# A change to a kernel

A Trainium2 kernel in raw Bass. Each change is traced through the code before it is run; then its result is given, and at the end why.

## The inputs

From the reference program:

~~~python
D_MODEL = 1024
BATCH = 1
SEQ = 512
DEPTH = 2
GRID_W = 64
CTX_LEN = 256
EPS = 1e-6
F_GROUPS = 4
F_GROUP_DIM = D_MODEL // 16
F_WIDTH = F_GROUPS * F_GROUP_DIM
M_HEADS = 4
M_HEAD_DIM = 3 * D_MODEL // 32
M_WIDTH = M_HEADS * M_HEAD_DIM
M_CHUNK = 64
K_CONV = 5
A_HEADS = 4
A_NOPE = 64
A_ROPE = 32
A_V = 3 * D_MODEL // 32
A_WIDTH = A_HEADS * A_V
Q_LORA = D_MODEL // 4
KV_LORA = D_MODEL // 8
Q_BLOCK = 128
ROPE_THETA = 10000.0
MLP_HIDDEN = 4 * D_MODEL
IN_WIDTHS = (F_WIDTH, M_WIDTH, M_WIDTH, M_WIDTH, M_WIDTH, 4 * M_HEADS, Q_LORA, KV_LORA, A_ROPE)
IN_WIDTH = F_WIDTH + 4 * M_WIDTH + 4 * M_HEADS + Q_LORA + KV_LORA + A_ROPE
MIX_WIDTH = F_WIDTH + M_WIDTH + A_WIDTH
HEAD_DIM = 64
A_Q_HEADS = 8
A_KV_HEADS = 2
B_GROUPS = ((128, 1), (512, 4), (2048, 16))
B_HEADS = 4
N_B = len(B_GROUPS)
D_FF = 4 * D_MODEL
A_Q_W = A_Q_HEADS * HEAD_DIM
A_KV_W = A_KV_HEADS * HEAD_DIM
B_W = B_HEADS * HEAD_DIM
IN_W = sum(IN_SIZES)
_drawn_inputs = setup_inputs
def setup_inputs(seed=0):
    out = dict(first_inputs(seed))
    for name, value in second_inputs(seed + 1).items():
        if name != "x":
            out[name + "_2"] = value
    return out
def setup_inputs(seed=0):
    import zlib
    import numpy as np
    out = dict(_drawn_inputs(seed))
    spreads = {}
    factors = {'g_norm1': 8.0,
     'g_norm2': 4.667,
     'g_mlstm': 8.0,
     'g_q_norm': 8.0,
     'g_kv_norm': 8.0,
     'g_final': 3.007,
     'g_mix_2': 4.308,
     'q_norm_a_2': 8.0,
     'k_norm_a_2': 8.0,
     'q_norm_b_2': 8.0,
     'k_norm_b_2': 8.0}
    for name, (base, spread) in spreads.items():
        noise = np.random.default_rng([zlib.crc32(name.encode()), seed]).standard_normal(out[name].shape)
        drawn = base * np.exp(spread * noise) if base else spread * noise
        out[name] = __import__('jax').numpy.asarray(drawn.astype(out[name].dtype))
    for name, factor in factors.items():
        out[name] = (out[name] * factor).astype(out[name].dtype)
    return out
~~~

## The kernel

This version passes the check below. Parts that the changes do not touch are left out, as marked.

~~~python
from contextlib import ExitStack, contextmanager
import concourse.bass as bass
from concourse import mybir
P = 128
D = 1024
KC = D // P
S = 512
C = 256
T_ALL = S + C
NT = S // P
NTC = T_ALL // P
EPS = 1e-6
MH, MD = 4, 96
NOPE, ROPE, AV = 64, 32, 96
# ... lines 15 to 18 left out
PAIR_COLS = 1024
QS, KS, VS = 96, 64, 96
HEADW = 2 * QS * 2 + KS + VS
PCOLS = 128
NEG = -1e30
# ... lines 24 to 30 stand in the diff
F32R = mybir.dt.float32r
ALU = mybir.AluOpType
ACT = mybir.ActivationFunctionType
AX = mybir.AxisListType
class Tally:
# ... lines 36 to 40 left out
        for i, per in self.frames:
# ... lines 42 to 44 left out
    def next(self, key, k=1):
        self.count[key] = self.count.get(key, 0) + k
        return self._value(key)
    def now(self, key, more=0):
        return self._value(key) + more
    @contextmanager
    def loop(self, n, name):
        where = (self.name, *self.path, name)
        per = self.per_pass.get(where, {})
        start = dict(self.count)
        tile = self.tile
        with self.e.Fori(0, n) as i:
            self.frames.append((i, per))
            self.path = (*self.path, name)
            yield i
            self.path = self.path[:-1]
            self.frames.pop()
        assert (self.tile - tile) % 2 == 0, where
        step = {k: v - start.get(k, 0) for k, v in self.count.items() if v != start.get(k, 0)}
        assert per in ({}, step), where
        self.per_pass[where] = step
        for k, v in step.items():
            self.count[k] += (n - 1) * v
def segments(n):
    return [(0, S)] if n == S else [(0, S), (S, n)]
def program(nc, io, per_pass):
    with ExitStack() as ctx:
        def sb(name, shape, dt=F32):
            return ctx.enter_context(nc.sbuf_tensor(name, shape, dt))
        def sem(name):
            return ctx.enter_context(nc.semaphore(name))
        x = sb("x", [P, KC, T_ALL])
        h_hi = sb("h_hi", [P, KC, T_ALL], F32R)
        h_lo = sb("h_lo", [P, KC, T_ALL], F32R)
        u_hi = sb("u_hi", [P, 4, T_ALL], F32R)
        u_lo = sb("u_lo", [P, 4, T_ALL], F32R)
        w_hi = [sb(f"w_hi{i}", [P, TILE], F32R) for i in range(2)]
        w_lo = [sb(f"w_lo{i}", [P, TILE], F32R) for i in range(2)]
        raw = [sb(f"raw{i}", [P, TILE]) for i in range(2)]
        arena = sb("arena", [P, ARENA])
        ident = sb("ident", [P, P])
# ... lines 86 to 91 stand in the diff
        eps = sb("eps", [P, 1])
        small = sb("small", [P, 80])
        pp = [ctx.enter_context(nc.psum_tensor(f"pair{i}", [P, PAIR_COLS], F32)) for i in range(4)]
        H32, U32 = h_hi[:].bitcast(F32), u_hi[:].bitcast(F32)
        def six(v):
            return v.rearrange("p a b -> p (a b)").rearrange("p (a b) -> p a b", b=S)
        u6_hi, u6_lo, U632 = six(u_hi[:]), six(u_lo[:]), six(U32)
        def area(off, *shape, parts=P):
            n = 1
            for s in shape:
                n *= s
            assert off + n <= ARENA, (off, shape)
            v = arena[0:parts, off:off + n]
            if len(shape) == 2:
                v = v.rearrange("p (a b) -> p a b", b=shape[1])
            if len(shape) == 3:
                v = v.rearrange("p (a b c) -> p a b c", b=shape[1], c=shape[2])
            return v
# ... lines 110 to 112 left out
        tile_used = sem("tile_used")
        job_act = sem("job_for_act")
        job_dve = sem("job_for_dve")
        pair_free = [sem(f"pair_free{i}") for i in range(4)]
        phase = sem("phase_done")
        phase_seen = sem("phase_seen")
# ... lines 119 to 121 left out
        const_in = {n: sem(f"const_in_{n}") for n in ("start", "fourier", "mla", "gqa", "dilated", "prm")}
        mod_in = [sem(f"mod_in{i}") for i in range(MOD_FIRST)]
        mod_used = sem("mod_used")
        act_dve = sem("act_dve")
        act_pool = sem("act_pool")
        act_pe = sem("act_pe")
        dve_act = sem("dve_act")
        dve_pe = sem("dve_pe")
# ... lines 130 to 149 left out
        x_in = sem("x_in")
        x_done = sem("x_chunk_final")
        h_ready = sem("h_chunk_ready")
        t_even = sem("x_scaled_even")
        mod_folded = sem("mod_folded")
        mod_first = [area(i * KC * 256, KC, 256) for i in range(MOD_FIRST)]
# ... lines 156 to 162 stand in the diff
        n_r = area(3 * T_ALL, T_ALL)
        n_t = [area((4 + i) * T_ALL, T_ALL) for i in range(2)]
        n_f = [area((6 + i) * T_ALL, T_ALL) for i in range(2)]
        m_r = [area((8 + i) * T_ALL, T_ALL) for i in range(2)]
# ... lines 167 to 187 left out
        W0 = D0 + 4 * T_ALL
        wgt = [[area(W0 + (d * 2 + i) * T_ALL, T_ALL) for i in range(2)] for d in range(2)]
        ce = [area(D0 + i * 772, 772, parts=MD) for i in range(2)]
        nms = [area(D0 + 2 * 772 + i * T_ALL, T_ALL, parts=36) for i in range(2)]
        HH0 = W0 + 8
        hh0 = area(HH0, NTC, MD)
        hh1 = area(HH0 + 576, NTC, MD)
# ... lines 195 to 200 stand in the diff
        a_acc = area(3840, T_ALL)
        a_r = area(4608, T_ALL)
        a_cos = area(5376, S, parts=96)
        a_sin = area(5888, S, parts=96)
        a_hw = area(6400, HEADW)
        a_qt = area(6944, T_ALL, parts=96)
        a_kt = area(7712, T_ALL, parts=96)
        a_t1 = area(8480, S, parts=96)
        a_t2 = area(8992, S, parts=96)
# ... lines 210 to 241 left out
        def head_units(n_q, q, k, v, scale, dv, chunks_ctx, p, pt, y):
            out = []
            for i in range(n_q):
                ctx_q = i >= NT
# ... lines 246 to 252 left out
        def pair_units(kind):
            out = []
            for u in range(2 * NT):
# ... lines 256 to 261 left out
                else:
# ... lines 263 to 266 left out
                    col = 128 * pr + 64 * hh
# ... lines 268 to 296 left out
        def decay_parts(j, d, ctx_q):
            cols, diag = spans(j, d, ctx_q)
            out = []
            for lo, hi in cols:
                if diag is None or not lo <= diag < hi:
                    out.append((negm_b[d], lo, hi))
                    continue
# ... lines 304 to 306 left out
                if diag + P < hi:
                    out.append((negm_b[d], diag + P, hi))
            return out
        S_PAIR = (1, 0, 1, 0, 1, 0)
# ... lines 311 to 324 stand in the diff
                    sp.wait_ge(w_lo_done, t.next(w_lo_done))
                    sp.dma_start(raw[slot][:], io["wt"][i * 2 + slot]).then_inc(raw_in[slot], 16)
            for slot in range(2):
                sp.wait_ge(raw_in[slot], 16 * (n_tiles // 2))
            sp.wait_ge(phase, N_PHASES * 4)
            sp.dma_start(io["out"], x[:, :, 0:S]).then_inc(out_done, 16)
            sp.wait_ge(out_done, 16)
        @block.tensor
        def _(pe):
            t = Tally(pe, "pe", per_pass)
            pe.sem_inc(tile_used, 2)
            pe.sem_inc(mod_used, MOD_FIRST)
            pe.sem_inc(pv_done, 2)
            def barrier():
                pe.drain().then_inc(phase, 1)
                pe.wait_ge(phase, t.next(phase, 4))
                pe.sem_inc(phase_seen, 1)
            def take_pair(p):
                pe.wait_ge(pair_free[p], t.next(pair_free[p]))
            def pair_read(p):
                pe.wait_ge(pair_free[p], t.now(pair_free[p], 1))
            def tile():
                slot = t.tile % 2
                t.tile += 1
                pe.wait_ge(w_lo_done, t.next("w_pe") + 2)
                return w_hi[slot], w_lo[slot]
            def passes(w, r):
                return ((w[0], r[0]), (w[0], r[1]), (w[1], r[0]))
            def feature_job(w, kc, rows, c0, m, width, rhs, n, p, signal, k_wait=None):
                take_pair(p)
                for k in range(kc):
                    if k_wait:
                        k_wait(k)
                    for i, (a, b) in enumerate(passes(w, rhs)):
                        for lo, hi in segments(n):
                            mm = pe.matmul(pp[p][0:m, lo:hi], a[0:rows, k * width + c0:k * width + c0 + m],
                                           b[0:rows, k, lo:hi], start=(k == 0 and i == 0),
                                           stop=(k == kc - 1 and i == 2))
                mm.then_inc(signal, 1)
            def plain_job(p, parts, signal):
                take_pair(p)
                for out, a, b, first, last in parts:
                    mm = pe.matmul(out, a, b, start=first, stop=last)
                mm.then_inc(signal, 1)
            U, H = (u_hi, u_lo), (h_hi, h_lo)
            def token_job(w, c0, m, width, toks, p, signal):
                take_pair(p)
                for at, tok in toks:
                    for k in range(KC):
                        for i, (a, b) in enumerate(passes(H, w)):
# ... lines 375 to 382 stand in the diff
                        out = pp[3][:, bass.ds(i * (4 * tiles) + (S + s * 4 + c * 2 + v), 3 - vectors)]
                        mm = pe.matmul(out, sums[:, v, c * P:(c + 1) * P], ones[:, 0:3 - vectors], start=True, stop=True)
# ... lines 385 to 403 stand in the diff
                plain_job(0, [(pp[0][:, a:b], ones[:], n_acc[:, a:b], True, True) for a, b in segments(n)], job_act)
            def h_wait(k):
                pe.wait_ge(h_ready, t.next(h_ready))
            def out_proj(kc, rows, n, tiles, per_tile, c_wide):
                j = 0
                for _ in range(tiles):
# ... lines 410 to 417 left out
            def mlp_group(n, layer, i, first_group):
# ... lines 419 to 428 left out
                if layer < 3:
                    for s in range(MOD_RING):
                        pe.wait_ge(mod_folded, t.next(mod_folded) + MOD_RING)
# ... lines 432 to 437 left out
            def fourier(n):
# ... lines 439 to 444 left out
                pe.wait_ge(const_in["fourier"], t.next("fourier", 16))
# ... lines 446 to 452 left out
                for c in range(2):
                    cols = [slice(c * 256 + a * P, c * 256 + (a + 1) * P) for a in range(2)]
                    parts = [(pp[c][:, 0:S], f_v[:, i, cols[a]], f_c[:, a, i, :], i + a == 0, i == NT - 1 and a == 1)
# ... lines 456 to 461 left out
            def mlstm(n):
                ctx_q = n > S
# ... lines 464 to 472 left out
                pe.wait_ge(dve_pe, t.next(dve_pe))
                for p, src in ((0, gi), (1, ga)):
                    take_pair(p)
                    for i in range(NTC):
                        mm = pe.transpose(pp[p][:, i * 36:(i + 1) * 36], src[:, i * P:(i + 1) * P], ident[0:36, 0:36])
                    mm.then_inc(job_dve if p == 0 else job_act, 1)
# ... lines 479 to 483 left out
                def turn_output():
                    pe.wait_ge(dve_pe, t.next(dve_pe))
                    take_pair(1)
                    for i in range(n // P):
                        mm = pe.transpose(pp[1][0:MD, i * P:(i + 1) * P], hh0[:, i, :], ident[:])
                    mm.then_inc(job_dve, 1)
                project()
                for h in range(MH):
                    for d in range(2):
                        pe.wait_ge(dve_pe, t.next(dve_pe))
                        plain_job(1 - d, [(pp[1 - d][:, a:b], ones[0:36, :], nms[d][:, a:b], True, True)
                                          for a, b in segments(T_ALL)], job_act)
                    if h + 1 < MH:
                        project()
                    if h:
# ... lines 499 to 504 stand in the diff
                        key = slice(258 + j * P, 258 + (j + 1) * P) if j < NT else slice((j - NT) * P, (j - NT + 1) * P)
                        parts = [(pp[p][:, 0:S], co[1][:, key], co[0][:, 258:258 + S], True, True)]
                        if j >= NT and ctx_q:
                            parts.append((pp[p][:, S:T_ALL], co[1][:, key], co[0][:, 0:C], True, True))
                        plain_job(p, parts, job_dve)
                    scores(0)
                    for j in range(NTC):
# ... lines 512 to 515 left out
                        for d in range(2):
                            pe.wait_ge(weighted, t.next(weighted))
                            for lo, hi in spans(j, d, ctx_q)[0]:
                                for at in range(lo, hi, P):
                                    i = at // P
                                    col = i * 97 if i < NT else S + (i - NT) * 97
                                    first = j == i == 0 or j == i == NT
                                    mm = pe.matmul(pp[2 + d][:, col:col + 97], wgt[d][j % 2][:, at:at + P],
                                                   va[:, j, h, :], start=first, stop=j == NTC - 1,
                                                   skip_group_check=True)
                            if d == 1:
                                mm.then_inc(pv_done, 1)
                turn_output()
                pe.wait_ge(dve_pe, t.next(dve_pe))
                out_proj(MH, MD, n, 2, 4, 512)
            def attend(units):
                m = len(units)
                for k in steps(units):
                    if k < m:
# ... lines 535 to 537 left out
                        for a, b, lo, hi in u["s"]:
                            mm = pe.matmul(pp[p][:, lo:hi], a, b, start=True, stop=True)
                        mm.then_inc(job_dve, 1)
                    if 0 <= k - 2 < m:
                        pe.wait_ge(probs_sb, t.next(probs_sb))
                    if 0 <= k - 1 < m:
                        u = units[k - 1]
                        pair_read((k - 1) % 2)
                        for c, _ in u["v"]:
                            mm = pe.transpose(pp[2][:, c:c + P], u["p"][:, c:c + P], ident[:])
                        mm.then_inc(probs_t, 1)
                    if 0 <= k - 3 < m:
                        u = units[k - 3]
                        pe.wait_ge(y_done, t.next(y_done))
                        if u["yt"]:
                            width, col = u["yt"]
                            if col == 0:
                                pe.wait_ge(yt_free, t.next(yt_free))
                            mm = pe.transpose(pp[3][0:width, S + col:S + col + P], u["y"][:, 0:width], ident[:])
                            if u["end"]:
                                mm.then_inc(job_act, 1)
                    if 0 <= k - 2 < m:
                        u = units[k - 2]
                        for i, (c, v) in enumerate(u["v"]):
                            mm = pe.matmul(pp[3][:, 0:u["dv"]], u["pt"][:, c:c + P], v,
# ... lines 563 to 644 left out
            def gates():
# ... lines 646 to 651 left out
                for _ in range(4):
                    w = tile()
                    for c in range(2):
                        take_pair(c)
                        for out, ks in ((0, range(4)), (S, range(4, 6))):
                            for k in ks:
                                for i, (a, b) in enumerate(passes(w, (u6_hi, u6_lo))):
                                    mm = pe.matmul(pp[c][:, out:out + S], a[:, k * 256 + c * P:k * 256 + (c + 1) * P],
# ... lines 660 to 687 left out
        def _(act):
            t = Tally(act, "act", per_pass)
            for p in range(4):
                act.sem_inc(pair_free[p], 1)
            def barrier():
                act.drain().then_inc(phase, 1)
                act.wait_ge(phase, t.next(phase, 4))
                act.sem_inc(phase_seen, 1)
            def finish(ins, *signals):
                ins.then_inc(own_act, 1)
                act.wait_ge(own_act, t.next(own_act))
                for s in signals:
                    act.sem_inc(s, 1)
            def split():
                slot = t.tile % 2
                t.tile += 1
                act.wait_ge(raw_in[slot], t.next(raw_in[slot], 16))
                act.wait_ge(tile_used, t.next("split"))
                act.activation(w_hi[slot][:], raw[slot][:], ACT.Copy).then_inc(w_hi_done, 1)
            def job(last=False):
                if last:
                    act.wait_ge(tile_used, t.now("split", 1))
                else:
                    act.wait_ge(job_act, t.next(job_act))
            def rsqrt_mean(out, psum, width, p, to=act_dve):
                finish(act.activation(out, psum, ACT.Ln, bias=eps[0:out.shape[0], 0:1], scale=1.0 / width),
                       *([pair_free[p]] if p is not None else []))
                act.activation(out, out, ACT.Exp, scale=-0.5).then_inc(to, 1)
            def load_mod(layer, slots, i, s):
                act.dma_start(slots[s].rearrange("p a b -> p (a b)"),
                              io["modw"][i * len(slots) + (layer * MODT + s)]).then_inc(mod_in[s], 16)
            def first_mod():
# ... lines 720 to 731 stand in the diff
                act.activation(n_sq[j % 2][:, 0:n], x[:, j, 0:n], ACT.Square).then_inc(act_dve, 1)
            def norm(n, which=None, fresh=False, early=None):
                if fresh:
                    for j in range(KC):
# ... lines 736 to 739 left out
                job()
                if which is None:
# ... lines 742 to 745 left out
                for j in range(KC):
# ... lines 747 to 750 left out
                    for s, (a, b) in enumerate(segments(n)):
                        ins = act.activation(h_hi[:, j, a:b], n_t[j % 2][:, a:b], ACT.Identity,
                                             bias=mod[:, 24 * which + j, s:s + 1], scale=gain[:, which, j, s:s + 1])
                    ins.then_inc(act_dve, 1)
# ... lines 755 to 796 left out
            def mlstm(n):
                ctx_q = n > S
# ... lines 799 to 810 left out
                for v in range(2):
                    split()
                    for i in range(3):
# ... lines 814 to 816 left out
                        act.activation(va[:, 2 * i:2 * i + 2, 2 * v:2 * v + 2, 0:MD], src, ACT.Copy)\
                           .then_inc(pair_free[p], 1)
                job()
                act.activation(emc.rearrange("p a b -> p (a b)"), pp[1][:, 0:NTC * 36], ACT.Exp).then_inc(pair_free[1], 1)
# ... lines 821 to 832 left out
                def output(h):
                    act.wait_ge(dve_act, t.next(dve_act))
                    act.activation(u_hi[0:MD, h, 0:n], yf[:, 0:n], ACT.Copy).then_inc(act_dve, 1)
                project()
                for h in range(MH):
# ... lines 838 to 846 left out
                    if h + 1 < MH:
                        project()
                    act.wait_ge(dve_act, t.next(dve_act))
                    if h:
                        output(h - 1)
# ... lines 852 to 857 stand in the diff
                            act.wait_ge(pool_act, t.next(pool_act))
                        else:
                            act.wait_ge(decay_free, free)
                        for d in range(2):
                            row = 32 * d + h
                            for src, lo, hi in decay_parts(j, d, ctx_q):
                                ins = act.activation(dec[d][j % 2][:, lo:hi], src[:, lo:hi], ACT.Exp,
                                                     bias=ac[:, j, row:row + 1])
                            ins.then_inc(act_dve, 1)
# ... lines 867 to 870 left out
            def attend(units, dest):
                m = len(units)
                for k in steps(units):
                    if 0 <= k - 4 < m and units[k - 4]["end"]:
                        job()
                        psum, hi, _, _ = dest(k - 4)
                        act.activation(hi, psum, ACT.Copy).then_inc(act_dve, 1)
                    if k < m:
# ... lines 879 to 881 left out
                        act.activation(u["p"][:, u["lo"]:u["hi"]], src[:, u["lo"]:u["hi"]], ACT.Exp,
                                       bias=nbc[:, k % 8:k % 8 + 1], scale=u["scale"],
                                       accum_out=rsc[:, k % 8:k % 8 + 1]).then_inc(pair_free[k % 2], 1)
# ... lines 885 to 889 left out
            def mla(n, layer):
                barrier()
                act.dma_start(arena[0:96, 5376:6400], io["mrope"]).then_inc(const_in["mla"], 16)
                act.dma_start(a_hw, io["headw"][layer * MH]).then_inc(head_w, 16)
# ... lines 894 to 936 left out
            def gqa():
                act.dma_start(arena[:, 0:B0], io["brope"][0]).then_inc(const_in["gqa"], 16)
                rope_chunks(1, 1, PKA, False)
                for i in range(2):
                    job(last=i == 1)
                    act.activation(g_va[:, 2 * i:2 * i + 2, :].rearrange("p a b -> p (a b)"), pp[i][:, 0:256], ACT.Copy)\
                       .then_inc(pair_free[i], 1)
# ... lines 944 to 946 left out
            def dilated():
                barrier()
                act.dma_start(arena[:, 0:B0], io["brope"][1]).then_inc(const_in["dilated"], 16)
                act.dma_start(d_mask.rearrange("p a b -> p (a b)"), io["mask"]).then_inc(const_in["dilated"], 16)
                for g in range(3):
                    split()
                    for i in range(2):
                        job(last=i == 1)
                        act.activation(d_v[:, g, 2 * i:2 * i + 2, :].rearrange("p a b -> p (a b)"), pp[i][:, 0:S],
                                       ACT.Copy).then_inc(pair_free[i], 1)
# ... lines 957 to 959 left out
            def gates():
# ... lines 961 to 968 left out
                for i in range(4):
                    split()
                    for c in range(2):
                        act.wait_ge(dve_act, t.next(dve_act))
                        act.activation(h_hi[:, 2 * i + c, 0:S], mx_f[2 * c], ACT.Copy).then_inc(act_dve, 1)
                barrier()
                for i in range(4):
                    split()
                    square(2 * i, S)
                    square(2 * i + 1, S)
# ... lines 979 to 985 stand in the diff
            for layer in range(2):
                n = T_ALL if layer == 0 else S
                norm(T_ALL, 0, fresh=layer == 0, early=fourier_constants)
                fourier(n)
# ... lines 990 to 1003 left out
        def _(dve):
            t = Tally(dve, "dve", per_pass)
            dve.sem_inc(w_lo_done, 2)
            dve.sem_inc(sq_free, 2)
            dve.sem_inc(decay_free, 2)
            dve.sem_inc(num_free, 1)
            dve.sem_inc(yt_free, 1)
            dve.sem_inc(rope_done, 2)
            dve.sem_inc(mod_folded, MOD_RING)
            def barrier():
                dve.drain().then_inc(phase, 1)
                dve.wait_ge(phase, t.next(phase, 4))
                dve.sem_inc(phase_seen, 1)
            def finish(ins, *signals):
                ins.then_inc(own_dve, 1)
                dve.wait_ge(own_dve, t.next(own_dve))
                for s in signals:
                    dve.sem_inc(s, 1)
            def split():
                slot = t.tile % 2
                t.tile += 1
                t.next("split")
                dve.wait_ge(w_hi_done, t.next(w_hi_done))
                dve.tensor_tensor(w_lo[slot][:], raw[slot][:], w_hi[slot][:].bitcast(F32), ALU.subtract)\
                   .then_inc(w_lo_done, 1)
            def job(last=False):
                if last:
                    dve.wait_ge(tile_used, t.now("split", 1))
                else:
                    dve.wait_ge(job_dve, t.next(job_dve))
            def heard(k=1):
                dve.wait_ge(act_dve, t.next(act_dve, k))
            def residual(j, n, p, which, squares=False):
                for s, (a, b) in enumerate(segments(n)):
                    ins = dve.scalar_tensor_tensor(x[:, j, a:b], pp[p][:, a:b], mod[:, 16 + 24 * which + j, s:s + 1],
                                                   x[:, j, a:b], ALU.mult, ALU.add)
                if not squares:
                    ins.then_inc(pair_free[p], 1)
# ... lines 1042 to 1047 left out
            def add_square(j, n):
                heard()
                if j == 0:
                    ins = dve.tensor_copy(n_acc[:, 0:n], n_sq[0][:, 0:n])
                else:
                    ins = dve.tensor_tensor(n_acc[:, 0:n], n_acc[:, 0:n], n_sq[j % 2][:, 0:n], ALU.add)
# ... lines 1054 to 1062 left out
            def fold(layer, s, w, sums, vectors, signal):
                dve.wait_ge(mod_in[s], t.next(mod_in[s], 16))
                dve.sem_inc(phase_seen, 1)
                for k in range(KC):
                    for v in range(vectors):
                        out, c = sums[:, v, :], cact[:, layer, k, v:v + 1]
                        if k == 0:
                            ins = dve.tensor_scalar(out, w[:, k, :], c, None, ALU.mult)
                        else:
                            ins = dve.scalar_tensor_tensor(out, w[:, k, :], c, out, ALU.mult, ALU.add)
                    finish(ins, *([signal] if k == KC - 1 else []))
            def first_mod():
                heard()
# ... lines 1076 to 1095 stand in the diff
                        if which == 0 and t.count.get("first", 0) == 0:
                            dve.sem_inc(x_done, 1)
                        add_square(j, n)
                    t.count["first"] = 1
                barrier()
                heard()
                if which is None:
                    for j in range(KC):
                        finish(dve.scalar_tensor_tensor(x[:, j, 0:n], x[:, j, 0:n], gfin[:, j:j + 1], n_r[:, 0:n],
                                                        ALU.mult, ALU.mult), x_done)
# ... lines 1106 to 1109 left out
                for j in range(KC):
# ... lines 1111 to 1114 left out
                    for s, (a, b) in enumerate(segments(n)):
                        ins = dve.tensor_scalar(n_f[j % 2][:, a:b], n_t[j % 2][:, a:b], gain[:, which, j, s:s + 1],
# ... lines 1117 to 1121 left out
            def mlp(n, layer):
                def ring_fold(s):
                    if layer < 3:
                        dve.wait_ge(mod_used, t.next(mod_used) + MOD_FIRST - MOD_RING)
                        fold(layer + 1, s, mod_ring[s], fold_ring[s], 2 if layer == 0 else 1, mod_folded)
                def group(last):
                    for half in range(2):
                        split()
                        for c in range(2):
# ... lines 1131 to 1134 left out
                            dve.tensor_tensor(u_lo[:, 2 * half + c, 0:n], m_f[c][:, 0:n], U32[:, 2 * half + c, 0:n],
                                              ALU.subtract).then_inc(hid_lo, 1)
                    for half in range(2):
                        split()
                        for c in range(4):
                            job(last=c == 3)
                            residual(4 * half + c, n, c % 2, 1, last and layer < 3)
                group(False)
                with t.loop(HID // GRP - 2, f"mlp{layer}"):
# ... lines 1144 to 1150 stand in the diff
                    job()
                    dve.tensor_copy(f_v[:, i, :], pp[i % 2][:, 0:512]).then_inc(pair_free[i % 2], 1)
                for c in range(2):
                    heard()
                    dve.tensor_tensor(u_lo[:, c, 0:n], pp[c][:, 0:n], U32[:, c, 0:n], ALU.subtract)\
                       .then_inc(pair_free[c], 1)
                out_proj(n, 1, 8)
            def mlstm(n):
                ctx_q = n > S
# ... lines 1160 to 1165 left out
                F, B_ = slice(0, 32), slice(32, 36)
                for src, dst in ((gx, gf), (gi, gp)):
# ... lines 1168 to 1170 left out
                    ins = dve.tensor_copy(dst[B_, C:T_ALL], src[B_, 0:S][:, ::-1])
# ... lines 1172 to 1178 left out
                for src, dst in ((gp, gi), (gb, ga), (gf, g_negm)):
# ... lines 1180 to 1182 left out
                    ins = dve.tensor_copy(dst[B_, 0:S], src[B_, C:T_ALL][:, ::-1])
                ins.then_inc(dve_pe, 1)
                split()
                job()
                dve.tensor_copy(ac.rearrange("p a b -> p (a b)"), pp[0][:, 0:NTC * 36]).then_inc(pair_free[0], 1)
# ... lines 1188 to 1192 left out
                def normalise(h):
                    groups = [(0, NT, 0)] + ([(NT, NTC, S)] if ctx_q else [])
                    for d in range(2):
# ... lines 1196 to 1199 left out
                        for lo, hi, at in groups:
                            ins = dve.tensor_copy(c_den[:, lo:hi], num(lo, hi, at)[:, :, 96])
# ... lines 1202 to 1206 left out
                        for lo, hi, at in groups:
                            ins = dve.tensor_tensor(out[:, lo:hi, :], num(lo, hi, at)[:, :, 0:96],
# ... lines 1209 to 1215 left out
                    dve.tensor_tensor(hh0[:, 0:nt, :], hh0[:, 0:nt, :],
                                      c_rr[:, 0:nt].unsqueeze(2).to_broadcast([P, nt, MD]), ALU.mult).then_inc(dve_pe, 1)
# ... lines 1218 to 1225 left out
                for h in range(MH):
                    for d in range(2):
                        row = 32 * d + h
                        dve.tensor_scalar(nms[d], g_negm, ident[0:36, row:row + 1], None, ALU.mult).then_inc(dve_pe, 1)
                    if h:
                        normalise(h - 1)
                    for a in range(2):
                        out = co[a][:, 0:770]
                        for k in range(5):
                            w = prm[0:MD, PCONV + (a * MH + h) * 5 + k:PCONV + (a * MH + h) * 5 + k + 1]
                            if k == 0:
                                ins = dve.tensor_scalar(out, pad[a][:, 0:770], w, None, ALU.mult)
                            else:
                                ins = dve.scalar_tensor_tensor(out, pad[a][:, k:k + 770], w, out, ALU.mult, ALU.add)
                            finish(ins, *([dve_act] if k == 4 else []))
                    for a in range(2):
                        dve.wait_ge(pool_dve, t.next(pool_dve))
                        finish(dve.reciprocal(ce[a][:, 0:770], ce[a][:, 0:770]))
                        finish(dve.scalar_tensor_tensor(co[a][:, 0:770], co[a][:, 0:770], MD ** -0.5 if a == 0 else 1.0,
                                                        ce[a][:, 0:770], ALU.mult, ALU.mult),
                               dve_pe, *([dve_act, dve_pool] if a else []))
                    if h + 1 < MH:
                        project()
                    if h:
                        output(h - 1)
# ... lines 1251 to 1256 stand in the diff
                        for d in range(2):
                            cols, _ = spans(j, d, ctx_q)
                            heard()
                            for lo, hi in cols:
                                ins = dve.tensor_tensor(wgt[d][j % 2][:, lo:hi], pp[S_PAIR[j]][:, lo:hi],
                                                        dec[d][j % 2][:, lo:hi], ALU.mult)
                            if d == 0:
                                ins.then_inc(weighted, 1)
                            else:
                                finish(ins, weighted, pair_free[S_PAIR[j]], decay_free)
# ... lines 1267 to 1270 left out
            def attend(units, dest):
                m = len(units)
                for k in steps(units):
                    if 0 <= k - 4 < m and units[k - 4]["end"]:
                        heard()
                        psum, _, hi32, lo = dest(k - 4)
                        dve.tensor_tensor(lo, psum, hi32, ALU.subtract).then_inc(yt_free, 1)
# ... lines 1278 to 1289 left out
                    if 0 <= k - 2 < m:
# ... lines 1291 to 1294 left out
                        dve.tensor_scalar(u["y"][:, u["y_col"]:u["y_col"] + u["dv"]], pp[3][:, 0:u["dv"]],
                                          rrc[:, c:c + 1], None, ALU.mult).then_inc(y_done, 1)
# ... lines 1297 to 1327 left out
            def rope_chunks(count, per_tile, dests):
                split()
                for i in range(count):
# ... lines 1331 to 1337 left out
                    dve.tensor_tensor(dests[i], r_tm[i % 2], r_r[i % 2], ALU.mult).then_inc(rope_done, 1)
# ... lines 1339 to 1351 left out
            def gates():
# ... lines 1353 to 1361 left out
                for i in range(4):
                    split()
                    for c in range(2):
# ... lines 1365 to 1367 left out
                        dve.tensor_tensor(a, pp[c][:, 0:S], gate[0][:, j, :], ALU.mult)
                        finish(dve.tensor_tensor(b, pp[c][:, S:2 * S], gate[1][:, j, :], ALU.mult), pair_free[c])
                        finish(dve.tensor_tensor(a, a, b, ALU.add), dve_act)
                        heard()
                        dve.tensor_tensor(h_lo[:, j, 0:S], a, H32[:, j, 0:S], ALU.subtract)
                barrier()
                for i in range(4):
                    split()
                    for c in range(2):
# ... lines 1377 to 1385 stand in the diff
                norm(T_ALL, 0, fresh=layer == 0)
                fourier(n)
                mlstm(n)
                mla(n)
# ... lines 1390 to 1401 left out
        def _(pool):
            t = Tally(pool, "pool", per_pass)
            pool.sem_inc(hid_full, 2)
            pool.sem_inc(hid_lo, 2)
            def barrier():
                pool.drain().then_inc(phase, 1)
                pool.wait_ge(phase, t.next(phase, 4))
                pool.sem_inc(phase_seen, 1)
            def norm(n):
                barrier()
                pool.wait_ge(act_pool, t.next(act_pool))
                for j in range(0, KC, 2):
                    if j:
                        pool.wait_ge(h_ready, t.next(h_ready, 2) - 1)
                    pool.tensor_tensor(n_t[0][:, 0:n], x[:, j, 0:n], n_r[:, 0:n], ALU.mult).then_inc(t_even, 1)
# ... lines 1417 to 1431 left out
            def mlstm(n):
                ctx_q = n > S
# ... lines 1434 to 1436 left out
                for a in range(2):
                    pool.memset(pad[a][:, 0:2], 0.0)
                    pool.memset(pad[a][:, 258:260], 0.0)
                    ins = pool.memset(pad[a][:, 772:774], 0.0)
                ins.then_inc(pool_dve, 1)
                for h in range(MH):
# ... lines 1443 to 1447 left out
                    for j in range(NTC):
# ... lines 1449 to 1451 left out
                        for d in range(2):
                            diag = spans(j, d, ctx_q)[1]
                            sign = 1 if d == 0 else -1
                            ins = pool.affine_select(out=dec[d][j % 2][:, diag:diag + P], in_=negm_b[d][:, diag:diag + P],
# ... lines 1456 to 1474 left out
            for layer in range(2, 4):
# ... lines 1476 to 1479 left out
                pool.wait_ge(const_in["dilated"], t.next("dilated", 32))
# ... lines 1481 to 1487 left out
def _w_tile(w, cols=None, rows=P):
    import numpy as np
    k = w.shape[0] // rows
    t = np.zeros((P, TILE), w.dtype)
    t[:rows, :k * w.shape[1]] = w.reshape(k, rows, -1).transpose(1, 0, 2).reshape(rows, -1)
    return t
# ... lines 1494 to 1501 left out
def _weights(a):
    import numpy as np
    tiles = []
    fw, mw = 256, MH * MD
    for l in range(2):
# ... lines 1507 to 1516 left out
        tiles.append(_w_tile(g))
        for v in range(2):
            tiles.append(_w_tile(w[:, v0 + 192 * v:v0 + 192 * (v + 1)]))
        qk = [_w_tile(np.concatenate([w[:, b + MD * h:b + MD * (h + 1)] for b in (q0, k0)], 1)) for h in range(MH)]
        tiles.append(qk[0])
# ... lines 1522 to 1527 stand in the diff
        tiles.append(_w_tile(w[:, cq0:cq0 + 256]))
        tiles.append(_w_tile(w[:, ckv0:ckv0 + 128]))
        kr = np.zeros((D, 192), w.dtype)
        kr[:, 64:96] = w[:, kr0:kr0 + 32]
        kr[:, 160:192] = w[:, kr0:kr0 + 32][:, _swap32()]
        tiles.append(_w_tile(kr))
        oa = o[fw + mw:]
        for c in range(2):
            tiles.append(_w_tile(oa[:, c * 512:(c + 1) * 512], rows=AV))
# ... lines 1537 to 1567 left out
def _constants():
# ... lines 1569 to 1580 left out
    parts = []
# ... lines 1582 to 1587 left out
    row, col = np.arange(S) // 64, np.arange(S) % 64
# ... lines 1589 to 1629 left out
    prm = np.zeros((4, P, PCOLS), f4)
    cv = np.zeros((4, P, KC, 2), f4)
    modw = np.zeros((4 * MODT, P, KC * 256), f4)
# ... lines 1633 to 1665 left out
    out.update(prm=prm, cv=np.ascontiguousarray(cv.transpose(1, 0, 2, 3).reshape(P, -1)), modw=modw, headw=headw)
    return out
_OUT = (P, KC, S)
def build(nc, arrays, per_pass):
    io = {k: nc.dram_tensor(f"in_{k}_dram", v.shape, F32, kind="ExternalInput").ap() for k, v in arrays.items()}
# ... lines 1671 to 1684 left out
~~~

## The check

Each version is built for the chip and then run in the instruction-level simulator with its race detector on. The run must end, and the outputs must be finite and agree with the reference within bounds. A version can fail by a data race, a semaphore race, a deadlock, NaN or inf, wrong values, a read of memory that it has not written, or a refusal by the build. The simulator fills memory that was never written with NaN and refuses most reads of bytes that still belong to an earlier tile. The race detector takes semaphore waits and drains, with what follows from them, as order. Queue order serves between TensorE's matmuls and transposes, except in the row-tile case below; on another engine it does not order a compute instruction's write after an earlier compute instruction's read, whatever the distance. It also counts as data races, when nothing orders them, two engines on one PSUM bank and 32-partition quadrant, reads included; two matmuls from different row tiles of one tiling mode into one bank and quadrant; and two Pool instructions in which different Q7 cores both read or both write the same 16 partitions, the cores being counted from each operand's start partition. A wait on an engine's compute instruction covers its earlier compute instructions. Most reads of SBUF or PSUM bytes last written under another tensor's name are refused, padding included.

## Change 1, to the kernel above

~~~diff
--- before.py
+++ after.py
@@ -24,7 +24,7 @@
 PB, PG1, PG2, PGQ, PGKV, PBI, PBF, PCONV, PGM = 0, 48, 56, 64, 66, 67, 68, 69, 109
 PQA, PKA, PQB = 64, 65, 66
 MODT = 24
-MOD_FIRST, MOD_RING = 6, 3
+MOD_FIRST, MOD_RING, MOD_UP = 6, 3, 12
 ARENA = 15360
 N_PHASES = 1 + 2 * 5 + 1 + 2 * 6 + 1
 F32 = mybir.dt.float32
@@ -86,6 +86,8 @@
         ones = sb("ones", [P, P])
         prm = sb("prm", [P, PCOLS])
         cact = sb("cact", [P, 4, KC, 2])
+        c_hi = sb("c_hi", [P, KC, 2], F32R)
+        c_lo = sb("c_lo", [P, KC, 2], F32R)
         mod = sb("mod", [P, 48, 2])
         gain = sb("gain", [P, 2, KC, 2])
         gfin = sb("gfin", [P, KC])
@@ -156,7 +158,7 @@
         mod_ring = [area(12 * T_ALL + i * KC * 256, KC, 256) for i in range(MOD_RING)]
         cvec = area(MOD_FIRST * KC * 256, 4, KC, 2)
         cexp = area(MOD_FIRST * KC * 256 + 4 * KC * 2, 4, KC, 2)
-        fold_first = [area(MOD_FIRST * KC * 256 + 8 * KC * 2 + i * S, 2, 256) for i in range(MOD_FIRST // 2)]
+        rows_first = [area(MOD_FIRST * KC * 256 + 8 * KC * 2 + i * 1024, 1024, parts=2) for i in range(2)]
         fold_ring = [area(4 * T_ALL + i * S, 2, 256) for i in range(MOD_RING)]
         n_sq = [area(i * T_ALL, T_ALL) for i in range(2)]
         n_acc = area(2 * T_ALL, T_ALL)
@@ -195,6 +197,7 @@
         hsq = area(HH0 + 1152, NTC, MD)
         yf = area(HH0 + 1728, T_ALL, parts=MD)
         og = area(OG0, T_ALL, parts=MD)
+        rows_late = area(W0 + 4 * T_ALL, 256)
         a_cq = area(0, 2, T_ALL)
         a_ckv = area(1536, T_ALL)
         a_sq = area(2304, 2, T_ALL)
@@ -311,14 +314,12 @@
         @block.sync
         def _(sp):
             t = Tally(sp, "sp", per_pass)
-            sp.dma_start(x[:].rearrange("p a b -> p (a b)"), io["xt"]).then_inc(x_in, 16)
-            with t.loop(MODT // MOD_FIRST, "mod") as i:
-                for s in range(MOD_FIRST):
-                    used = t.next(mod_used)
-                    if s % 2 == 0:
-                        sp.wait_ge(mod_used, used)
-                        sp.dma_start(mod_first[s].rearrange("p a b -> p (a b)"), io["modw"][i * MOD_FIRST + s])\
-                          .then_inc(mod_in[s], 16)
+            for ti in range(0, MOD_UP, 2):
+                sp.wait_ge(mod_used, ti + 1)
+                sp.dma_start(mod_first[ti % MOD_FIRST].rearrange("p a b -> p (a b)"), io["modw"][ti])\
+                  .then_inc(mod_in[ti % MOD_FIRST], 16)
+                if ti == 4:
+                    sp.dma_start(x[:].rearrange("p a b -> p (a b)"), io["xt"]).then_inc(x_in, 16)
             n_tiles = io["wt"].shape[0]
             with t.loop(n_tiles // 2, "tiles") as i:
                 for slot in range(2):
@@ -375,8 +376,6 @@
                             mm = pe.matmul(pp[p][:, at:at + m], a[:, k, tok], b[:, k * width + c0:k * width + c0 + m],
                                            start=(k == 0 and i == 0), stop=(k == KC - 1 and i == 2))
                 mm.then_inc(signal, 1)
-            def mod_column(tiles, i, at):
-                return pp[3][:, bass.ds(i * (4 * tiles) + (S + at), 2)]
             def folded_products(tiles, i, s, sums, vectors):
                 for c in range(2):
                     for v in range(vectors):
@@ -385,19 +384,42 @@
                 mm.then_inc(mod_used, 1)
             def first_mod():
                 pe.wait_ge(dve_pe, t.next(dve_pe))
-                pe.sem_inc(phase_seen, 1)
-                with t.loop(MODT // MOD_FIRST, "mod") as i:
-                    for s in range(MOD_FIRST):
-                        if s % 2:
-                            pe.wait_ge(dve_pe, t.next(dve_pe))
-                            folded_products(MOD_FIRST, i, s, fold_first[s // 2], 2)
-                            continue
-                        pe.wait_ge(mod_in[s], t.next(mod_in[s], 16))
-                        for c in range(2):
-                            for k in range(KC):
-                                mm = pe.matmul(mod_column(MOD_FIRST, i, s * 4 + c * 2), mod_first[s][:, k, c * P:(c + 1) * P],
-                                               cact[:, 0, k, :], start=(k == 0), stop=(k == KC - 1))
-                        mm.then_inc(mod_used, 1)
+                def turn(g):
+                    pe.wait_ge(dve_pe, t.next(dve_pe))
+                    for c in range(8):
+                        mm = pe.transpose(pp[3][:, S + 16 * g + 2 * c:S + 16 * g + 2 * c + 2],
+                                          rows_first[g % 2][:, c * P:(c + 1) * P], ident[0:2, 0:2])
+                    mm.then_inc(job_dve, 1)
+                for ti in range(MOD_UP):
+                    g, at = ti // 4, ti % 4 * 256
+                    if ti % 4 == 0:
+                        take_pair(g)
+                    pe.wait_ge(mod_in[ti % MOD_FIRST], t.next(mod_in[ti % MOD_FIRST], 16))
+                    for k in range(KC):
+                        mm = pe.matmul(pp[g][0:2, at:at + 256], cact[:, 0, k, :], mod_first[ti % MOD_FIRST][:, k, :],
+                                       start=(k == 0), stop=(k == KC - 1))
+                    mm.then_inc(mod_used, 1)
+                    if ti == 7:
+                        turn(0)
+                turn(1)
+                turn(2)
+            def late_mod():
+                for m in range(3):
+                    w = tile()
+                    take_pair(m % 2)
+                    for k in range(KC):
+                        for i, (a, b) in enumerate(((c_hi, w[0]), (c_lo, w[0]), (c_hi, w[1]))):
+                            mm = pe.matmul(pp[m % 2][0:2, 0:256], a[:, k, :], b[:, k * 256:(k + 1) * 256],
+                                           start=(k == 0 and i == 0), stop=(k == KC - 1 and i == 2))
+                    mm.then_inc(tile_used, 1)
+                take_pair(1)
+                for m in range(3):
+                    pe.wait_ge(act_pe, t.next(act_pe))
+                    for c in range(2):
+                        mm = pe.transpose(pp[1][:, 4 * m + 2 * c:4 * m + 2 * c + 2],
+                                          rows_late[32 * m:32 * m + 2, c * P:(c + 1) * P],
+                                          ident[32 * m:32 * m + 2, 32 * m:32 * m + 2])
+                mm.then_inc(job_dve, 1)
             def norm(n):
                 barrier()
                 pe.wait_ge(dve_pe, t.next(dve_pe))
@@ -499,6 +521,8 @@
                         turn_output()
                     w = tile()
                     feature_job(w, KC, P, 0, MD, 96, H, n, 0, tile_used)
+                    if ctx_q:
+                        late_mod()
                     pe.wait_ge(dve_pe, t.next(dve_pe, 2))
                     def scores(j):
                         p = S_PAIR[j]
@@ -720,12 +744,10 @@
                 act.dma_start(prm[:], io["prm"][0]).then_inc(const_in["prm"], 16)
                 act.wait_ge(const_in["start"], 48)
                 act.activation(cexp, cvec, ACT.Exp, scale=-1.0).then_inc(act_dve, 1)
-                with t.loop(MODT // MOD_FIRST, "mod") as i:
-                    for s in range(MOD_FIRST):
-                        used = t.next(mod_used)
-                        if s % 2:
-                            act.wait_ge(mod_used, used)
-                            load_mod(0, mod_first, i, s)
+                for ti in range(1, MOD_UP, 2):
+                    act.wait_ge(mod_used, ti + 1)
+                    load_mod(0, mod_first, ti // MOD_FIRST, ti % MOD_FIRST)
+                act.wait_ge(x_in, 16)
             def square(j, n):
                 act.wait_ge(x_done, t.next(x_done))
                 act.wait_ge(sq_free, t.next(sq_free))
@@ -852,6 +874,12 @@
                     split()
                     job(last=True)
                     finish(act.activation(og[:, 0:n], pp[0][0:MD, 0:n], ACT.Exp, scale=-1.0), pair_free[0], act_pool)
+                    if ctx_q:
+                        for m in range(3):
+                            split()
+                            job(last=True)
+                            finish(act.activation(rows_late[32 * m:32 * m + 2, :], pp[m % 2][0:2, 0:256], ACT.Copy),
+                                   pair_free[m % 2], act_pe)
                     for j in range(NTC):
                         free = t.next(decay_free)
                         if j < NT or ctx_q:
@@ -979,7 +1007,6 @@
             act.dma_start(ident[:], io["ident"]).then_inc(const_in["start"], 16)
             act.dma_start(gfin[:], io["gfin"]).then_inc(const_in["start"], 16)
             act.dma_start(cvec.rearrange("p a b c -> p (a b c)"), io["cv"]).then_inc(const_in["start"], 16)
-            act.wait_ge(x_in, 16)
             barrier()
             first_mod()
             split()
@@ -1076,20 +1103,39 @@
                 finish(dve.tensor_scalar(cexp, cexp, 1.0, None, ALU.add))
                 finish(dve.reciprocal(cexp, cexp))
                 finish(dve.tensor_tensor(cact[:], cvec, cexp, ALU.mult), dve_pe)
-                with t.loop(MODT // MOD_FIRST, "mod"):
-                    for s in range(1, MOD_FIRST, 2):
-                        fold(0, s, mod_first[s], fold_first[s // 2], 2, dve_pe)
-                for s in range(0, MOD_FIRST, 2):
-                    t.next(mod_in[s], 16 * (MODT // MOD_FIRST))
-                set_mod(MODT)
-            def set_mod(tiles):
+                finish(dve.tensor_copy(c_hi[:], cact[:, 0]))
+                dve.tensor_tensor(c_lo[:], cact[:, 0], c_hi[:].bitcast(F32), ALU.subtract)
+                for g in range(MOD_UP // 4):
+                    dve.wait_ge(mod_used, t.next(mod_used, 4) + MOD_FIRST)
+                    finish(dve.tensor_copy(rows_first[g % 2], pp[g][0:2, :]), pair_free[g], dve_pe)
                 dve.wait_ge(const_in["prm"], t.next("prm", 16))
-                dve.wait_ge(mod_used, t.next(mod_used, tiles) + MOD_FIRST)
+                for g in range(MOD_UP // 4):
+                    job()
+                finish(dve.tensor_tensor(mod[:, 0:24, :], pp[3][:, S:S + 48].rearrange("p (a b) -> p a b", b=2),
+                                         prm[:, PB:PB + 24].unsqueeze(2).to_broadcast([P, 24, 2]), ALU.add))
+                set_gain(0, PG1)
+                for s in range(MOD_FIRST):
+                    t.next(mod_in[s], 16 * (MOD_UP // MOD_FIRST))
+            def late_mod(h):
+                for m in range(3):
+                    split()
+                job()
+                finish(dve.tensor_tensor(mod[:, 24 + 6 * h:30 + 6 * h, :],
+                                         pp[1][:, 0:12].rearrange("p (a b) -> p a b", b=2),
+                                         prm[:, PB + 24 + 6 * h:PB + 30 + 6 * h].unsqueeze(2).to_broadcast([P, 6, 2]),
+                                         ALU.add), pair_free[1])
+                if h == MH - 1:
+                    set_gain(1, PG2)
+            def set_gain(which, col):
+                dve.scalar_tensor_tensor(gain[:, which], mod[:, 24 * which + 8:24 * which + 16, :], 1.0,
+                                         prm[:, col:col + 8].unsqueeze(2).to_broadcast([P, 8, 2]), ALU.add, ALU.mult)
+            def set_mod():
+                dve.wait_ge(const_in["prm"], t.next("prm", 16))
+                dve.wait_ge(mod_used, t.next(mod_used, 0) + MOD_FIRST)
                 finish(dve.tensor_tensor(mod[:], pp[3][:, S:S + 96].rearrange("p (a b) -> p a b", b=2),
                                          prm[:, PB:PB + 48].unsqueeze(2).to_broadcast([P, 48, 2]), ALU.add))
-                for which, col in ((0, PG1), (1, PG2)):
-                    dve.scalar_tensor_tensor(gain[:, which], mod[:, 24 * which + 8:24 * which + 16, :], 1.0,
-                                             prm[:, col:col + 8].unsqueeze(2).to_broadcast([P, 8, 2]), ALU.add, ALU.mult)
+                set_gain(0, PG1)
+                set_gain(1, PG2)
             def norm(n, which=None, fresh=False):
                 if fresh:
                     for j in range(KC):
@@ -1144,7 +1190,7 @@
                     group(False)
                 group(True)
                 if layer < 3:
-                    set_mod(0)
+                    set_mod()
             def fourier(n):
                 split()
                 for i in range(n // P):
@@ -1251,6 +1297,8 @@
                     split()
                     dve.wait_ge(pool_dve, t.next(pool_dve))
                     dve.reciprocal(og[:, 0:n], og[:, 0:n])
+                    if ctx_q:
+                        late_mod(h)
                     for j in range(NTC):
                         job()
                         dve.wait_ge(pv_done, t.next(pv_done))
@@ -1377,9 +1425,9 @@
                         job(last=c == 1)
                         residual(2 * i + c, S, c, 0, squares=True)
             dve.wait_ge(const_in["start"], 48)
-            dve.wait_ge(x_in, 16)
             barrier()
             first_mod()
+            dve.wait_ge(x_in, 16)
             split()
             for layer in range(2):
                 n = T_ALL if layer == 0 else S
@@ -1522,6 +1570,9 @@
         for h in range(MH):
             tiles += qk[h + 1:h + 2]
             tiles.append(_w_tile(w[:, o0 + MD * h:o0 + MD * (h + 1)]))
+            if l == 0:
+                tiles += [_w_tile(a["w_mod"][l][:, 256 * (MOD_UP + 3 * h + m):256 * (MOD_UP + 3 * h + m + 1)])
+                          for m in range(3)]
         om = o[fw:fw + mw]
         for c in range(2):
             tiles.append(_w_tile(om[:, c * 512:(c + 1) * 512], rows=MD))
~~~

### Trace

**Step 1. The diff, hunk by hunk.**
- Constants: `MOD_UP` = 12.
- New SBUF: `c_hi`, `c_lo` [128, 8, 2] F32R.
- Arena: `fold_first` goes; `rows_first` (2 × 1024 words, 2 partitions) and `rows_late` (256 words at `W0 + 4*T_ALL`) come.
- SP: 6 even tiles of `modw`, unrolled; the load of `x` moves behind tile 4.
- PE: `first_mod` rewritten with rows in `pp[0..2][0:2]` and transposes into `pp[3]` bank 1; `late_mod` new, using pairs 0 and 1, `tile_used`, `act_pe`, `job_dve`. It is called in `mlstm` when `ctx_q`.
- ACT: odd tiles unrolled; `x_in` wait moved; three splits and row copies per head.
- DVE: row evacuation, `late_mod`, `set_gain`, `set_mod()`; `x_in` wait moved.
- Weights: 3 `w_mod` tiles after each output-gate tile of layer 0.

**Step 2. Start-up loads and `mod_used`.** PE starts it at 6. SP waits `ti + 1`: ti=0 needs 1, ti=6 needs 7 (tile 0 consumed, slot 0 free), ti=10 needs 11 (tile 4 consumed, slot 4). ACT at ti=7 needs 8, and `load_mod(0, mod_first, 1, 1)` gives index 7, slot 1. Each `mod_in[s]` receives 32 in total, one DMA at a time, because the second load follows the PE instruction that came after the first wait. DVE advances its tally by 16·2 for each slot, so its later ring wait starts at 48. Its `mod_used` tally is 12: ring waits are 13+3, 14+3, 15+3 = 18, equal to the value left here. The ACT tally no longer advances `mod_used`. Whether ACT uses that tally in the MLP is in left-out lines, so nothing is concluded from it.

**Step 3. Does anything read `x` early?** `x_done` is raised by DVE, which now waits `x_in` after `first_mod` and before its split. ACT waits `x_in` at the end of its own `first_mod`. Pool reads `x` in `norm` only after a barrier which ACT and DVE reach past those waits. The moved waits still cover the readers.

**Step 4. `first_mod` rows.** For g=0, tiles 0..3 write `pp[0][0:2]` at 0, 256, 512, 768; each output is 256 fp32 within one bank. The `start` at column 256 clears bits of a bank whose first group is already finished, so no sum is lost. DVE waits 4+6=10, 14, 18. `rows_first[0]` is rewritten at g=2 after 18; tile 11's matmul follows `turn(0)` (issued at ti=7) on PE, and a wait covers earlier ones. `rows_first[1]` is written once. `take_pair(g)` uses the initial credits, and DVE returns one each. The last word is 12288 + 128 + 2048 = 14464, below 15360.

**Step 5. `turn`.** Columns S+16g+2c run from S to S+47 for g=0..2, matching `pp[3][:, S:S + 48]`. All inputs start at partition 0, hence one row tile. DVE waits three `job()`s before reading, so no engine shares that bank. `dve_pe` is waited once for `cact` and once per turn; DVE raises it four times. Balanced. The transposes are fp32 to fp32, with K=2 and `ident[0:2, 0:2]`.

**Step 6. Tile stream of `late_mod`.** The weight order per head is qk[h+1], gate, three mod tiles; PE does `project`, `tile()` for the gate, then three `tile()`s. ACT runs one split ahead: after the gate's `split(); job(last=True)`, m=0 splits mod tile 1 and waits for mod tile 0's consumption. DVE splits three times as well. Twelve added tiles keep slot parity. The columns 256·(12+3h+m) end at 6144, giving `mod` columns 24+6h..29+6h. `ctx_q` is true only for layer 0, matching `l == 0`.

**Step 7. Pairs in `late_mod`.** m=0 takes pair 0, freed by ACT after `og`; m=1 takes pair 1; m=2 takes pair 0 after ACT's m=0 copy; the fourth take is pair 1 after ACT's m=1 copy. DVE frees pair 1 in its `finish`. Each take has its return, and DVE's splits come before its `job()`, so no cycle appears. `c_lo` has no semaphore of its own, but the barriers between it and `mlstm` drain DVE.

**Step 8. The three late transposes.** The code is `pe.transpose(pp[1][:, 4 * m + 2 * c:...], rows_late[32 * m:32 * m + 2, ...], ident[32 * m:32 * m + 2, ...])`. Here the [2, 128] rows are one operand and the 2×2 identity the other; the contraction K=2 starts at partition 0 for m=0, 32 for m=1, 64 for m=2. The Trainium skill's TensorE page says that the row position of a tile follows where the SBUF operands start, so these are row tiles 0, 32 and 64. The outputs are columns 0..3, 4..7 and 8..11 on all 128 partitions of `pp[1]`: one 2 KiB bank, all four quadrants. The Trainium skill's PSUM page says that different row tiles may not access one PSUM bank at the same time, and software must keep them apart. Disjoint columns do not help.

**Step 9. Is there a wait between them?** Between m=0 and m=1 stands only `pe.wait_ge(act_pe, ...)`. ACT raises that after copying `pp[m % 2][0:2, 0:256]`, which depends on `tile_used` from the earlier matmul of tile m. All three row matmuls precede all three transposes on PE, so ACT's increments for m=1 and m=2 never depend on the transpose of m=0. The transposes carry no increment except the final `mm.then_inc(job_dve, 1)`. Nothing drains PE. Queue order is expressly not enough across row tiles of one tiling mode that write one bank and quadrant, so the pair m=0/m=1 is unordered, and so is m=1/m=2, both K=2 from partitions 32 and 64.

**Step 10. Other places.** The ACT copy from partition 0 to 32m stays on quadrant starts, 2 partitions, fp32. `rows_late` begins exactly at the end of `wgt` (W0 + 4·768); its distance to `og` rests on `OG0`, which is left out. Its reuse in the next head follows a later PE increment on `tile_used`, after the transposes.

**Step 11. Weighing.** Start-up, counts and tile order close on printed lines. The late transposes write one bank and quadrant from three row tiles without order, already in head 0 of layer 0. Their values would probably be right, so the race detector should be what rejects the version. The forecast is a data race in PSUM, the remaining doubt being which tiling mode the simulator assigns to the K=2 transposes.

Verdict before the run: it fails with a data race (chance of passing: 10 in 100).

### Result

The version failed with a data race.

~~~text
PsumBankConflict: PSUM bank conflict (core 0): PE WRITE(pair1) and the earlier PE WRITE(pair1) both use PSUM bank 2, partitions 0-31, and nothing orders them: the earlier instruction is PE instruction #1064 and engine PE is only synchronized with PE instructions through #1038. PSUM collision: two Tensor Engine matmuls from different row tiles (stationary operands at SBUF partitions 0 and 32, tiling mode 32x128) write the same PSUM bank quadrant (partitions 0-127 and 0-127) without ordering. The PE array runs different row tiles of one tiling mode concurrently; on trn2 this is NRT error 1004 (PSUM_COLLISION) at 4 or more fp32 columns per matmul and silently wrong sums at 1-2 columns.
Prior Instruction I-1265 :  PE Matmult out=[dt.float32@pair1_set+2:[[1024, 128], [1, 2]]] in=[dt.float32@ident_set:[[128, 2], [1, 2]], dt.float32@arena_set+15200:[[15360, 2], [1, 128]]] start_tensor_calc=True stop_tensor_calc=True is_transpose=True tile_size=(32, 128) tile_position=(0, 0) 
Current Instruction I-1267 :  PE Matmult wait:S[act_pe]>=2 out=[dt.float32@pair1_set+4:[[1024, 128], [1, 2]]] in=[dt.float32@ident_set+4128:[[128, 2], [1, 2]], dt.float32@arena_set+506592:[[15360, 2], [1, 128]]] start_tensor_calc=True stop_tensor_calc=True is_transpose=True tile_size=(32, 128) tile_position=(32, 0) 
~~~

## Trying a fix

Step 8 found it, and step 9 its missing wait. The two instructions are the second transpose of m=0, reading `arena` at 15200 = 15072 + 128, and the first of m=1 at 32 * 15360 + 15072. The repair tried here makes each m wait for the completed transposes of the previous m.

~~~diff
--- before.py
+++ after.py
@@ -128,4 +128,5 @@
         act_pool = sem("act_pool")
         act_pe = sem("act_pe")
+        late_turned = sem("late_turned")
         dve_act = sem("dve_act")
         dve_pe = sem("dve_pe")
@@ -420,4 +421,7 @@
                                           rows_late[32 * m:32 * m + 2, c * P:(c + 1) * P],
                                           ident[32 * m:32 * m + 2, 32 * m:32 * m + 2])
+                    if m < 2:
+                        mm.then_inc(late_turned, 1)
+                        pe.wait_ge(late_turned, t.next(late_turned))
                 mm.then_inc(job_dve, 1)
             def norm(n):
~~~

The second transpose of m=0 and of m=1 now raises `late_turned`, and PE waits for it before the next row tile; that wait also covers the first transpose. Each of four heads adds two increments and two waits, so the count stays balanced, and `job_dve` is untouched. One more semaphore is needed. The remaining doubt is a second fault hidden so far, such as `rows_late` meeting `og`, or a `mod_used` wait in left-out MLP lines. Chance of passing: 77 in 100.

The patched version passed the check.

The run confirms that completion waits on `late_turned` between the three row tiles satisfy the check, and that neither doubt of the forecast, `rows_late` meeting `og` or a left-out `mod_used` wait, made this version fail. The patched version was not run on a chip. The patch cures the fault and keeps all of the change. It gives up only the overlap of one m's transposes with the next.

## Why change 1 failed

The rule is that TensorE queue order does not separate different row tiles of one tiling mode that write one PSUM bank and quadrant. It comes from the check's text and from the Trainium skill's PSUM page. Before the change these `mod` columns came from products over all 128 partitions, so no two row tiles met in a bank.

A chip would likely be harmed: the page and the message report silently wrong sums at 1-2 columns, and these outputs have 2. Not run on a chip.

The trace in hindsight. Steps 8 and 9 decided the case, and both hold. The message confirms the m=0/m=1 pair; m=1/m=2 is not named, but the same code supports it, and the patch orders both. Step 11's "Their values would probably be right" can stand only for the simulator, and no printed value tests it there; for a chip the page reports wrong sums at 1-2 columns. The open doubt there, the tiling mode, is settled by `tile_size=(32, 128)`. Steps 2 and 10 left points on unseen lines (ACT's use of its `mod_used` tally, `OG0`); the patched version leaves both places as the change made them, and it passed.

To carry over. When small matmuls or transposes take operands from different 32-partition starts, check that no two row tiles of one tiling mode write the same PSUM bank and 32-partition quadrant unless the later is ordered, directly or through another engine's wait, after the completion of the earlier; disjoint columns and PE queue order do not separate them.
